# A change to a kernel

A Trainium2 kernel in Tile. Each change is traced through the code before it is run; then its result is given, and at the end why.

## The inputs

From the reference program:

~~~python
D_MODEL = 1024
BATCH = 1
SEQ = 512
DEPTH = 1
MEM_LEN = 256
EPS = 1e-6
GDN_HEADS = 4
GDN_DK = 128
GDN_DV = 128
GDN_CONV = 4
GDN_CHUNK = 64
QK_A = GDN_HEADS * GDN_DK
V_A = GDN_HEADS * GDN_DV
QKV_A = 2 * QK_A + V_A
CONV_CH = 512
CONV_K = 31
XA_HEADS = 4
XA_DH = 128
XA_W = XA_HEADS * XA_DH
N_BRANCH = 3
FFN_DIM = 2816
FFN_CONV = 3
IN_DIM = QKV_A + GDN_HEADS + GDN_HEADS + V_A + 2 * CONV_CH + XA_W + N_BRANCH * D_MODEL
kernel_name = "hybrid_gdn_conformer_xattn_block"
_drawn_inputs = setup_inputs
def setup_inputs(seed: int = 0) -> dict:
    key = jax.random.key(seed)
    ks = jax.random.split(key, 32)
    f32 = jnp.float32
    L = DEPTH
    def nrm(k, shape, fan_in):
        return jax.random.normal(k, shape, f32) * (fan_in ** -0.5)
    def gain(k, shape):
        return 1.0 + 0.02 * jax.random.normal(k, shape, f32)
    def bias(k, shape):
        return 0.02 * jax.random.normal(k, shape, f32)
    dt = jnp.exp(jax.random.uniform(ks[5], (L, GDN_HEADS), f32, math.log(1e-3), math.log(1e-1)))
    return {
        'x': jax.random.normal(ks[0], (BATCH, SEQ, D_MODEL), f32),
        'mem': jax.random.normal(ks[1], (BATCH, MEM_LEN, D_MODEL), f32),
        'norm_mix': gain(ks[2], (L, D_MODEL)),
        'w_in': nrm(ks[3], (L, D_MODEL, IN_DIM), D_MODEL),
        'gdn_conv_w': nrm(ks[4], (L, GDN_CONV, QKV_A), GDN_CONV),
        'gdn_dt_bias': dt + jnp.log(-jnp.expm1(-dt)),
        'gdn_a_log': jnp.log(jax.random.uniform(ks[6], (L, GDN_HEADS), f32, 1.0, 16.0)),
        'gdn_norm': gain(ks[7], (L, GDN_DV)),
        'w_gdn_out': nrm(ks[8], (L, V_A, D_MODEL), V_A),
        'cc_glu_b': bias(ks[9], (L, 2 * CONV_CH)),
        'cc_dw_w': nrm(ks[10], (L, CONV_K, CONV_CH), CONV_K),
        'cc_dw_b': bias(ks[11], (L, CONV_CH)),
        'cc_ln_w': gain(ks[12], (L, CONV_CH)),
        'cc_ln_b': bias(ks[13], (L, CONV_CH)),
        'w_cc_out': nrm(ks[14], (L, CONV_CH, D_MODEL), CONV_CH),
        'mem_norm': gain(ks[15], (L, D_MODEL)),
        'w_mem_kv': nrm(ks[16], (L, D_MODEL, 2 * XA_W), D_MODEL),
        'w_xa_out': nrm(ks[17], (L, XA_W, D_MODEL), XA_W),
        'gate_b': bias(ks[18], (L, N_BRANCH * D_MODEL)),
        'w_o': nrm(ks[19], (L, D_MODEL, D_MODEL), D_MODEL),
        'norm_ffn': gain(ks[20], (L, D_MODEL)),
        'w_up': nrm(ks[21], (L, D_MODEL, 2 * FFN_DIM), D_MODEL),
        'ffn_dw_w': nrm(ks[22], (L, FFN_CONV, FFN_DIM), FFN_CONV),
        'ffn_dw_b': bias(ks[23], (L, FFN_DIM)),
        'w_down': nrm(ks[24], (L, FFN_DIM, D_MODEL), FFN_DIM),
        'norm_final': gain(ks[25], (D_MODEL,)),
    }
def setup_inputs(seed=0):
    import zlib
    import numpy as np
    out = dict(_drawn_inputs(seed))
    spreads = {}
    factors = {'norm_mix': 4.114,
     'gdn_norm': 8.0,
     'cc_glu_b': 32.901,
     'cc_dw_b': 23.786,
     'cc_ln_w': 58.944,
     'cc_ln_b': 64.0,
     'mem_norm': 8.0,
     'gate_b': 8.0,
     'norm_ffn': 13.792,
     'ffn_dw_b': 19.186,
     'norm_final': 7.821}
    for name, (base, spread) in spreads.items():
        noise = np.random.default_rng([zlib.crc32(name.encode()), seed]).standard_normal(out[name].shape)
        drawn = base * np.exp(spread * noise) if base else spread * noise
        out[name] = __import__('jax').numpy.asarray(drawn.astype(out[name].dtype))
    for name, factor in factors.items():
        out[name] = (out[name] * factor).astype(out[name].dtype)
    return out
~~~

## The kernel

This version passes the check below.

~~~python
from collections import deque
from contextlib import ExitStack
import numpy as np
import concourse.bass as bass
import concourse.tile as tile
from concourse import mybir
from concourse._compat import with_exitstack
F32 = mybir.dt.float32
F32R = mybir.dt.float32r
AF = mybir.ActivationFunctionType
ALU = mybir.AluOpType
AX = mybir.AxisListType
P = 128
S = 512
LAG = 2
POOLC = (5, 6)
POOLX = ()
XQ = 4
WARM = 10
NSLOT = 72
D = 1024
KD = D // P
M = 256
H = 4
NT = S // P
F = 2816
NJ = F // P
EPS = 1e-6
SCALE = 128.0 ** -0.5
NEG = -1e30
_VEC = [("nmix", KD), ("nmem", KD), ("gconv", 12 * 4), ("gnorm", 1), ("glub", 8), ("dww", 4 * 31), ("dwb", 4),
        ("lnw", 4), ("lnb", 4), ("gateb", 24), ("nffn", KD), ("fdw", NJ * 3), ("fdb", NJ), ("nfin", KD),
        ("dt", H), ("alog", H), ("wab", KD * 8)]
VOFF, _o = {}, 0
for _n, _w in _VEC:
    VOFF[_n] = (_o, _w)
    _o += _w
NVEC = _o
_CM = [("ident", P), ("cum", P), ("suf", P), ("one", P), ("mid", P), ("neg", P), ("blk", P), ("par", 64), ("sel8", 8), ("sel4", 4), ("fold", 8)]
COFF, _o = {}, 0
for _n, _w in _CM:
    COFF[_n] = (_o, _w)
    _o += _w
NCM = _o
@with_exitstack
def hybrid_kernel(ctx: ExitStack, tc: tile.TileContext, xT, memT, wall, vecs, cms, yT):
    nc = tc.nc
    PS = bass.MemoryType.PSUM
    const = ctx.enter_context(tc.tile_pool(name="const", bufs=1))
    tp = ctx.enter_context(tc.tile_pool(name="tp", bufs=1))
    wraw = ctx.enter_context(tc.tile_pool(name="wraw", bufs=4))
    wsp = ctx.enter_context(tc.tile_pool(name="wsp", bufs=4))
    cp = ctx.enter_context(tc.tile_pool(name="cp", bufs=1))
    dp = ctx.enter_context(tc.tile_pool(name="dp", bufs=1, space=bass.MemoryType.DRAM))
    psm = ctx.enter_context(tc.tile_pool(name="psm", bufs=3, space=PS))
    psg = ctx.enter_context(tc.tile_pool(name="psg", bufs=4, space=PS))
    pss = ctx.enter_context(tc.tile_pool(name="pss", bufs=1, space=PS))
    ctx.enter_context(tc.manual_schedule(engines={mybir.EngineType.PE, mybir.EngineType.SP}))
    uid = [0]
    def nm(p):
        uid[0] += 1
        return f"{p}{uid[0]}"
    slots = deque(range(NSLOT))
    owner = {}
    low = [99]
    def T(shape=(P, S), dt=F32, n="t"):
        i = slots.popleft()
        low[0] = min(low[0], len(slots))
        t = tp.tile(list(shape), dt, name=nm(n), tag=f"slot{i}")
        owner[t.tensor.name] = i
        return t
    def free(*ts):
        for t in ts:
            slots.append(owner.pop(t.tensor.name))
    def C(shape, dt=F32, n="c"):
        return cp.tile(list(shape), dt, name=nm(n))
    def MM():
        return psm.tile([P, S], F32, name=nm("mm"), tag="mm")
    def G(shape=(P, S)):
        return psg.tile(list(shape), F32, name=nm("g"), tag="g")
    def SM(shape):
        return pss.tile(list(shape), F32, name=nm("sm"), tag="sm")
    V, A, G_, PE = nc.vector, nc.scalar, nc.gpsimd, nc.tensor
    def f(t):
        return t.bitcast(F32)
    def sl(t):
        return slice(t * P, (t + 1) * P)
    phases = {}
    def act(ph, out, in_, func, **kw):
        i = A.activation(out, in_, func, **kw)
        for j in phases.get(ph - 1, ()):
            tc.add_manual_dep(i.ins, j.ins.name,
                              mybir.DependencyInfo(mybir.DependencyClass.NoSync, mybir.DependencyReason.DATA),
                              reason="table phase")
        phases.setdefault(ph, []).append(i)
    def MNE(o, i, w):
        V.tensor_scalar(o, i, w, None, op0=ALU.mult)
    def split(src, hi, lo, scale=None, eng=V):
        if scale is None:
            A.copy(hi, src)
            eng.tensor_tensor(lo, src, f(hi), op=ALU.subtract)
        else:
            A.activation(hi, src, AF.Copy, scale=scale)
            V.scalar_tensor_tensor(lo, src, scale, f(hi), op0=ALU.mult, op1=ALU.subtract)
    def run(main, *bgs):
        cnt = [0.0] * len(bgs)
        for _ in main:
            for i, (g, period) in enumerate(bgs):
                cnt[i] += 1
                while cnt[i] >= period:
                    cnt[i] -= period
                    next(g, None)
    def drain(g):
        n = 0
        for _ in g:
            n += 1
        if n: print("drained", n)
    def chain(*gs):
        for g in gs:
            yield from g
    def rr(*gs):
        gs = list(gs)
        while gs:
            for g in list(gs):
                try:
                    next(g)
                    yield
                except StopIteration:
                    gs.remove(g)
    def pause(n):
        for _ in range(n):
            yield
    vec = const.tile([P, NVEC], F32, name="vec")
    cm = const.tile([P, NCM], F32, name="cm")
    mraw = [T((P, 2, M), n="mraw") for _ in range(4)]
    nc.sync.dma_start(vec[:, :2 * KD], vecs[:, :2 * KD])
    def vc(n, i=0, w=1):
        o = VOFF[n][0]
        return vec[:, o + i:o + i + w]
    def cmat(n):
        o, w = COFF[n]
        return cm[:, o:o + w]
    ident = cmat("ident")
    ones = const.tile([P, 1], F32, name="ones")
    V.memset(ones, 1.0)
    mhalf = const.tile([P, 16], F32, name="mhalf")
    G_.memset(mhalf, -0.5)
    warm = T(n="warm")
    V.memset(warm, 1.0)
    act(0, warm[:, :1], ones, AF.Exp)
    ps = G()
    for _ in range(WARM):
        PE.matmul(ps[:, :P], warm[:, P:2 * P], warm[:, :P], start=True, stop=True)
    free(warm)
    chunks = {}
    state = [0]
    AHEAD = 4
    pos = [4 * KD]
    def fetch(upto):
        while state[0] < min(upto, wall.shape[0]):
            c = state[0]
            raw = wraw.tile([P, 8 * P], F32, name=nm("raw"), tag="raw")
            n = 4 * P if c < 2 else 8 * P
            for o in range(0, 8 * P, n):
                nc.sync.dma_start(raw[:, o:o + n], wall[c][:, o:o + n])
            hi = wsp.tile([P, 8 * P], F32R, name=nm("whi"), tag="whi")
            lo = wsp.tile([P, 8 * P], F32R, name=nm("wlo"), tag="wlo")
            for o in range(0, 8 * P, n):
                c_ = slice(o, o + n)
                split(raw[:, c_], hi[:, c_], lo[:, c_], eng=G_ if c in POOLC else V)
            chunks[c] = (hi, lo)
            state[0] += 1
    def wtile(i, n=1):
        fetch(i // 8 + AHEAD)
        hi, lo = chunks[i // 8]
        o = (i % 8) * P
        return hi[:, o:o + n * P], lo[:, o:o + n * P]
    last = [None]
    def proj(ps, xh, xl, at=None):
        n = len(xh)
        for k in range(n):
            hi, lo = wtile(pos[0] if at is None else at + k)
            if at is None:
                pos[0] += 1
            PE.matmul(ps, hi, xh[k], start=(k == 0), stop=False)
            PE.matmul(ps, hi, xl[k], start=False, stop=False)
            last[0] = PE.matmul(ps, lo, xh[k], start=False, stop=(k == n - 1))
            yield
    def paced(ins):
        tc.add_manual_dep(ins.ins, last[0].ins.name,
                          mybir.DependencyInfo(mybir.DependencyClass.NoSync, mybir.DependencyReason.DATA),
                          reason="pace")
    def colsum(ps, sqs, ts):
        for t in ts:
            for i, s in enumerate(sqs):
                PE.matmul(ps[:, t:t + 1], s[:, sl(t)], ones, start=(i == 0), stop=(i == len(sqs) - 1))
    def invroot(dst, src, scale):
        n = dst.shape[1]
        t = C((P, n))
        V.tensor_scalar(t, src, float(scale), EPS, op0=ALU.mult, op1=ALU.add)
        G_.tensor_tensor(dst, t, mhalf[:, :n], op=ALU.pow)
    def bcast(ps, r, nt):
        for t in range(nt):
            PE.matmul(ps[:, sl(t)], r[:, t:t + 1].to_broadcast([P, P]), ident, start=True, stop=True)
    def rows(src, nt, nq, rt):
        hl = C((P, nt, 2 * nq), F32R)
        V.tensor_copy(hl[:, :, :nq], src)
        V.tensor_tensor(hl[:, :, nq:], src, f(hl[:, :, :nq]), op=ALU.subtract)
        yield from pause(1)
        ps = SM((P, S))
        for t in range(nt):
            PE.transpose(ps[:2 * nq, sl(t)], f(hl[:, t]), ident)
        A.copy(rt, ps[:2 * nq, :nt * P])
        yield
    def squares(tiles, add):
        acc = None
        for t in tiles:
            s = T(n="sq")
            A.activation(s, t, AF.Square)
            if acc is not None:
                add.tensor_tensor(s, s, acc, op=ALU.add)
                free(acc)
            acc = s
        return acc
    x = [T(n="x") for _ in range(KD)]
    mn = [T((P, 2, M), n="mn") for _ in range(4)]
    mh = [T((P, 2, M), F32R, n="mh") for _ in range(4)]
    ml = [T((P, 2, M), F32R, n="ml") for _ in range(4)]
    def load_mem(i):
        nc.sync.dma_start(mraw[i], memT[:, 2 * i:2 * i + 2])
        for k in range(2):
            MNE(mn[i][:, k], mraw[i][:, k], vc("nmem", 2 * i + k))
        split(mn[i], mh[i], ml[i])
    load_mem(0)
    fetch(1)
    load_mem(1)
    fetch(2)
    load_mem(2)
    load_mem(3)
    for k in range(KD):
        nc.sync.dma_start(x[k], xT[:, k])
        if k == XQ:
            fetch(3)
    nc.sync.dma_start(vec[:, 2 * KD:], vecs[:, 2 * KD:])
    nc.sync.dma_start(cm, cms)
    fetch(6)
    msq = squares([m.rearrange("p a b -> p (a b)") for m in mraw], G_)
    G_.tensor_tensor(msq[:, :M], msq[:, :M], msq[:, M:], op=ALU.add)
    free(*mraw)
    rm, rx = C((P, 2)), C((P, NT))
    rmb = T((P, M), n="rmb")
    hh, hl = [], []
    def memnorm():
        yield from pause(6)
        ps = SM((P, 2))
        colsum(ps, [msq], range(2))
        free(msq)
        invroot(rm, ps, 1.0 / D)
        yield from pause(5)
        ps = G((P, M))
        bcast(ps, rm, 2)
        V.tensor_copy(rmb, ps)
        yield
    def xnorm():
        xsq = [squares(x[:4], V), squares(x[4:], V)]
        yield from pause(11)
        ps = SM((P, NT))
        colsum(ps, xsq, range(NT))
        free(*xsq)
        invroot(rx, ps, 1.0 / D)
        yield from pause(2)
        ps = G()
        bcast(ps, rx, NT)
        for k in range(KD):
            t = T(n="h")
            V.scalar_tensor_tensor(t, x[k], vc("nmix", k), ps, op0=ALU.mult, op1=ALU.mult)
            a, b = T(dt=F32R, n="hh"), T(dt=F32R, n="hl")
            split(t, a, b, eng=G_ if k in POOLX else V)
            free(t, x[k])
            hh.append(a)
            hl.append(b)
        yield
    km = [(T((P, 2, M), F32R, n="kmh"), T((P, 2, M), F32R, n="kml")) for _ in range(2)]
    vm = [(T(dt=F32R, n="vmh"), T(dt=F32R, n="vml")) for _ in range(2)]
    def mem_kv():
        vps = [MM(), MM()]
        for k in range(KD):
            wh, wl = wtile(4 * k, 4)
            for m in range(2):
                a, b = mh[k // 2][:, k % 2, sl(m)], ml[k // 2][:, k % 2, sl(m)]
                PE.matmul(vps[m], a, wh, start=(k == 0), stop=False)
                PE.matmul(vps[m], a, wl, start=False, stop=False)
                PE.matmul(vps[m], b, wh, start=False, stop=(k == KD - 1))
                yield
        for m in range(2):
            t = T(n="vm")
            A.activation(t, vps[m], AF.Copy, scale=rm[:, m:m + 1])
            split(t, *vm[m], eng=G_)
            free(t)
        for h in range(H):
            ps = MM()
            yield from proj(ps[:, :M], [mh[k // 2][:, k % 2] for k in range(KD)],
                            [ml[k // 2][:, k % 2] for k in range(KD)])
            t = T((P, M), n="km")
            V.tensor_tensor(t, ps[:, :M], rmb, op=ALU.mult)
            split(t, *(a[:, h % 2] for a in km[h // 2]), eng=G_)
            free(t)
        free(rmb, *mn, *mh, *ml)
    wab = [T((P, 4, P), F32R, n="wab") for _ in range(2)]
    for i in range(2):
        wv = vc("wab", 32 * i, 32).rearrange("p (k c) -> p k c", c=8)
        G_.memset(f(wab[i]), 0.0)
        A.copy(wab[i][:, :, :8], wv)
        V.tensor_tensor(wab[i][:, :, 8:16], wv, f(wab[i][:, :, :8]), op=ALU.subtract)
    gm, gx = memnorm(), xnorm()
    next(gx)
    run(mem_kv(), (gm, 1), (gx, 1))
    drain(gx)
    def C16():
        return C((P, NT, H))
    beta = C16()
    edec = C((P, 3, NT, H))
    eg, ekd, egl = edec[:, 0], edec[:, 1], edec[:, 2]
    dec = [T((P, H, P), n="dec") for _ in range(NT)]
    grow = T((16, S), F32R, n="grow")
    sel8 = const.tile([16, 8], F32R, name="sel8")
    V.tensor_copy(sel8, cmat("sel8")[:16])
    sel4 = const.tile([8, 4], F32R, name="sel4")
    V.tensor_copy(sel4, cmat("sel4")[:8])
    ps_ab = MM()
    def rep(ap):
        return ap.unsqueeze(1).to_broadcast([P, NT, H])
    def proj_ab():
        for k in range(KD):
            w = wab[k // 4][:, k % 4]
            PE.matmul(ps_ab, w, hh[k], start=(k == 0), stop=False)
            PE.matmul(ps_ab, w, hl[k], start=False, stop=(k == KD - 1))
        free(*wab)
    def decay():
        abT = T((16, S), n="abT")
        V.tensor_copy(abT, ps_ab[:16])
        yield from pause(2)
        ps = SM((P, NT, 8))
        for t in range(NT):
            PE.matmul(ps[:, t], abT[:, sl(t)], cmat("fold")[:16], start=True, stop=True)
        free(abT)
        sa, sb, sc, sd = C16(), C16(), C16(), C16()
        ab = C((P, NT, 8))
        V.tensor_copy(ab, ps)
        ealog = C((P, H))
        act(0, ealog, vc("alog", 0, H), AF.Exp)
        V.tensor_tensor(sa, ab[:, :, :H], rep(vc("dt", 0, H)), op=ALU.add)
        V.scalar_tensor_tensor(sb, sa, -1.0, sa, op0=ALU.mult, op1=ALU.max)
        act(0, sb, sb, AF.Exp, scale=-1.0)
        V.tensor_scalar(sc, sb, 1.0, None, op0=ALU.add)
        V.scalar_tensor_tensor(sb, sc, -1.0, sb, op0=ALU.add, op1=ALU.subtract)
        V.reciprocal(sd, sc)
        V.tensor_tensor(sb, sb, sd, op=ALU.mult)
        act(0, sc, sc, AF.Ln)
        V.tensor_tensor(sc, sc, sb, op=ALU.subtract)
        V.scalar_tensor_tensor(sa, sa, 0.0, sc, op0=ALU.max, op1=ALU.add)
        V.scalar_tensor_tensor(sa, sa, -1.0, rep(ealog), op0=ALU.mult, op1=ALU.mult)
        act(0, beta, ab[:, :, H:], AF.Exp, scale=-1.0)
        V.tensor_scalar(beta, beta, 1.0, None, op0=ALU.add)
        V.reciprocal(beta, beta)
        yield from pause(8)
        ps = SM((P, 4, NT, H))
        for i, n in enumerate(("cum", "suf", "one", "mid")):
            PE.matmul(ps[:, i], cmat(n), sa, start=True, stop=True)
        act(0, edec, ps[:, :3], AF.Exp)
        mg = C((P, NT, 8))
        V.tensor_copy(mg[:, :, :H], ps[:, 3])
        V.tensor_copy(mg[:, :, H:], eg)
        yield from pause(3)
        yield from rows(mg, NT, 8, grow)
        yield from pause(2)
        for h in range(H):
            ps = G()
            PE.matmul(ps, sel8[:, h:h + 1].to_broadcast([16, P]), grow, start=True, stop=True)
            for t in range(NT):
                V.scalar_tensor_tensor(dec[t][:, h], ps[:, sl(t)], mg[:, t, h:h + 1], cmat("neg"),
                                       op0=ALU.subtract, op1=ALU.add)
            yield
        for t in range(NT):
            act(0, dec[t], dec[t], AF.Exp)
    qc = []
    def proj_qc():
        for h in range(H):
            ps = MM()
            yield from proj(ps, hh, hl)
            qh, ql = T(dt=F32R, n="qch"), T(dt=F32R, n="qcl")
            split(ps, qh, ql)
            qc.append((qh, ql))
    och, ocl = [None] * H, [None] * H
    pps = []
    def scores(hp):
        for t in range(NT):
            ps = G((P, 2, M))
            for i in range(2):
                qh, ql = qc[2 * hp + i]
                kh, kl = km[hp]
                PE.matmul(ps[:, i], qh[:, sl(t)], kh[:, i], start=True, stop=False)
                PE.matmul(ps[:, i], qh[:, sl(t)], kl[:, i], start=False, stop=False)
                PE.matmul(ps[:, i], ql[:, sl(t)], kh[:, i], start=False, stop=True)
            nmx = C((P, 2))
            V.tensor_reduce(nmx, ps, axis=AX.X, op=ALU.max)
            V.tensor_scalar(nmx, nmx, -SCALE, None, op0=ALU.mult)
            e, z = T((P, 2, M), n="e"), C((P, 2))
            for i in range(2):
                act(0, e[:, i], ps[:, i], AF.Exp, scale=SCALE, bias=nmx[:, i:i + 1], accum_out=z[:, i:i + 1])
            V.reciprocal(z, z)
            for i in range(2):
                V.tensor_scalar(e[:, i], e[:, i], z[:, i:i + 1], None, op0=ALU.mult)
            pps.append(e)
            yield
        free(*km[hp], *qc[2 * hp], *qc[2 * hp + 1])
    def mixmem(hp):
        for i in range(2):
            h = 2 * hp + i
            pT = [(T(dt=F32R, n="pTh"), T(dt=F32R, n="pTl")) for _ in range(2)]
            for m in range(2):
                ps = G()
                for t in range(NT):
                    PE.transpose(ps[:, sl(t)], pps[hp * NT + t][:, i, sl(m)], ident)
                split(ps, *pT[m])
                yield
            yield
            ps = G()
            for m in range(2):
                (vh, vl), (ph, pl) = vm[m], pT[m]
                PE.matmul(ps, vh[:, sl(h)], ph, start=(m == 0), stop=False)
                PE.matmul(ps, vh[:, sl(h)], pl, start=False, stop=False)
                PE.matmul(ps, vl[:, sl(h)], ph, start=False, stop=(m == 1))
            och[h], ocl[h] = T(dt=F32R, n="och"), T(dt=F32R, n="ocl")
            split(ps, och[h], ocl[h])
            for a in pT:
                free(*a)
            yield
        free(*pps[hp * NT:(hp + 1) * NT])
        if hp:
            for a in vm:
                free(*a)
    proj_ab()
    gd = decay()
    run(proj_qc(), (gd, 1))
    drain(gd)
    u, cc = [], []
    def proj_glu(part):
        for c in range(4):
            ps = MM()
            yield from proj(ps, hh, hl)
            t = T(n="u")
            if part == 0:
                A.activation(t, ps, AF.Identity, bias=vc("glub", c))
                u.append(t)
            else:
                act(1, t, ps, AF.Sigmoid, bias=vc("glub", 4 + c))
                V.tensor_tensor(u[c], u[c], t, op=ALU.mult)
                free(t)
    def conv31():
        for c in range(4):
            a = T(n="cc")
            cc.append(a)
            V.tensor_scalar(a, u[c], vc("dww", c * 31 + 30), vc("dwb", c), op0=ALU.mult, op1=ALU.add)
            yield
            for s in range(1, 31):
                paced(V.scalar_tensor_tensor(a[:, s:], u[c][:, :S - s], vc("dww", c * 31 + 30 - s), a[:, s:],
                                             op0=ALU.mult, op1=ALU.add))
                yield
            free(u[c])
    ga = chain(scores(0), scores(1), mixmem(0), mixmem(1))
    run(proj_glu(0), (ga, 1))
    drain(ga)
    run(proj_glu(1))
    def proj_conv(dst, c0):
        for c in range(c0, c0 + 4):
            ps = MM()
            yield from proj(ps, hh, hl)
            t = T(n="qkv")
            A.activation(t, ps, AF.Copy, scale=vc("gconv", c * 4 + 3))
            for s in range(1, 4):
                V.scalar_tensor_tensor(t[:, s:], ps[:, :S - s], vc("gconv", c * 4 + 3 - s), t[:, s:],
                                       op0=ALU.mult, op1=ALU.add)
            act(2, t, t, AF.Silu)
            dst.append(t)
    sz = []
    def proj_z():
        for h in range(H):
            ps = MM()
            yield from proj(ps, hh, hl)
            t = T(n="sz")
            act(2, t, ps, AF.Silu)
            sz.append(t)
    q, k_, v = [], [], []
    rq, rk = C16(), C16()
    kbc, kgc, kdc = C16(), C16(), C16()
    at = [T((P, H, P), n="at") for _ in range(NT)]
    qkm = []
    NB = P // 32
    d_in = dp.tile([NT * H * NB, 32 * P + 32], F32, name="d_in")
    d_out = dp.tile([NT * H * NB, 32, 2, 32], F32, name="d_out")
    tc32 = C((P, NT * H, 2, 32))
    def cb(c16, t):
        return c16[:, t].unsqueeze(2).to_broadcast([P, H, P])
    def l2(r, src):
        ps = SM((P, NT, H))
        for h in range(H):
            s = T(n="sq")
            A.activation(s, src[h], AF.Square)
            for t in range(NT):
                PE.matmul(ps[:, t, h:h + 1], s[:, sl(t)], ones, start=True, stop=True)
            free(s)
            yield
        invroot(r.rearrange("p t h -> p (t h)"), ps.rearrange("p t h -> p (t h)"), 1.0)
    def gdn_k():
        yield from l2(rk, k_)
        V.tensor_tensor(kbc, beta, rk, op=ALU.mult)
        V.tensor_tensor(kgc, kbc, eg, op=ALU.mult)
        V.tensor_tensor(kdc, ekd, rk, op=ALU.mult)
        yield from pause(6)
        krow = T((8, S), F32R, n="krow")
        yield from rows(kbc, NT, H, krow)
        yield from pause(2)
        kb = []
        for h in range(H):
            ps = G()
            PE.matmul(ps, sel4[:, h:h + 1].to_broadcast([8, P]), krow, start=True, stop=True)
            t = T(n="kb")
            V.tensor_tensor(t, k_[h], ps, op=ALU.mult)
            kb.append(t)
            yield
        free(krow)
        wr = d_in.rearrange("(t b) x -> t (b x)", t=NT * H)[:, :P * P].rearrange("t (p i) -> p t i", p=P)
        for t in range(NT):
            G_.tensor_tensor(dec[t], dec[t], cb(rk, t), op=ALU.mult)
            ps = G((P, H, P))
            for h in range(H):
                PE.matmul(ps[:, h], k_[h][:, sl(t)], kb[h][:, sl(t)], start=True, stop=True)
            V.tensor_tensor(at[t], ps, dec[t], op=ALU.mult)
            A.dma_start(wr[:, t * H:(t + 1) * H], at[t])
            yield
        free(*kb)
    def gdn_q():
        yield from l2(rq, q)
        for t in range(NT):
            ps = G((P, H, P))
            for h in range(H):
                PE.matmul(ps[:, h], k_[h][:, sl(t)], q[h][:, sl(t)], start=True, stop=True)
            o = T((P, H, P), n="qkm")
            V.tensor_tensor(o, ps, dec[t], op=ALU.mult)
            free(dec[t])
            qkm.append(o)
            yield
        for h in range(H):
            ps = G()
            PE.matmul(ps, sel8[:, H + h:H + h + 1].to_broadcast([16, P]), grow, start=True, stop=True)
            V.tensor_tensor(q[h], q[h], ps, op=ALU.mult)
            yield
        free(grow)
    def base_inverse():
        n = NT * H * NB
        blk = [T((n, 16, 32), n="blk") for _ in range(2)]
        ti = [T((n, 32, 16), n="ti") for _ in range(2)]
        rd = d_in[:, :32 * P].rearrange("q (j i) -> q j i", j=32)
        for a in range(2):
            A.dma_start(blk[a], rd[:, 16 * a:16 * a + 16, :32])
            G_.memset(ti[a], 0.0)
            G_.memset(ti[a].rearrange("p i c -> p (i c)")[:, 256 * a:256 * a + 256:17], 1.0)
        yield from pause(4)
        tmp = [T((n, S), n="tmp") for _ in range(2)]
        for j in range(31):
            for a, eng in enumerate((G_, V)):
                w, m = min(j + 1 - 16 * a, 16), 31 - j
                if w <= 0:
                    continue
                t = tmp[a][:, :m * w].rearrange("p (i c) -> p i c", c=w)
                eng.tensor_tensor(t, blk[j // 16][:, j % 16, j + 1:].unsqueeze(2).to_broadcast([n, m, w]),
                                  ti[a][:, j, :w].unsqueeze(1).to_broadcast([n, m, w]), op=ALU.mult)
                d = ti[a][:, j + 1:, :w]
                eng.tensor_tensor(d, d, t, op=ALU.subtract)
        free(*tmp, *blk)
        tit = [T((n, 16, 32), n="tit") for _ in range(2)]
        for a in (1, 0):
            V.tensor_copy(tit[a], ti[a].rearrange("p i c -> p c i"))
            A.dma_start(d_out[:, :, 0, 16 * a:16 * a + 16], ti[a])
            A.dma_start(d_out[:, 16 * a:16 * a + 16, 1], tit[a])
        free(*ti, *tit)
        A.dma_start(tc32.rearrange("p t a c -> p t (a c)"),
                    d_out.rearrange("(t b) i a c -> (b i) t (a c)", b=NB))
        yield
    tts, kds, kgs, vbs = [None] * NT, [None] * NT, [None] * NT, [None] * NT
    osq, oz = [], []
    st = [None]
    blkm = cmat("blk").rearrange("p (b c) -> p b c", c=32)
    parm = cmat("par").rearrange("p (b c) -> p b c", c=32)
    def invert(t):
        tc_ = tc32[:, t * H:(t + 1) * H]
        tm, tt_ = T((P, H, 64), n="tm"), T((P, H, P), n="tt")
        tts[t] = tt_
        G_.tensor_tensor(tm.rearrange("p h (b c) -> p h b c", c=32),
                         tc_[:, :, 0].unsqueeze(2).to_broadcast([P, H, 2, 32]),
                         parm.unsqueeze(1).to_broadcast([P, H, 2, 32]), op=ALU.mult)
        G_.tensor_tensor(tt_.rearrange("p h (b c) -> p h b c", c=32),
                         tc_[:, :, 1].unsqueeze(2).to_broadcast([P, H, NB, 32]),
                         blkm.unsqueeze(1).to_broadcast([P, H, NB, 32]), op=ALU.mult)
        lo = [slice(64 * p, 64 * p + 32) for p in range(2)]
        up = [slice(64 * p + 32, 64 * p + 64) for p in range(2)]
        ps = G((P, H, 32))
        for h in range(H):
            for a, b in zip(lo, up):
                PE.matmul(ps[b, h], at[t][a, h, b], tc_[a, h, 0], start=True, stop=True)
        m1 = T((P, H, 32), n="m1")
        for b in up:
            A.copy(m1[b], ps[b])
        yield
        px, py = G((P, H, 32)), G((P, H, 32))
        for h in range(H):
            for a, b in zip(lo, up):
                PE.matmul(px[b, h], tc_[b, h, 1], m1[b, h], start=True, stop=True)
                PE.matmul(py[a, h], m1[b, h], tc_[b, h, 1], start=True, stop=True)
        for a, b in zip(lo, up):
            V.tensor_scalar(tm[b, :, :32], px[b], -1.0, None, op0=ALU.mult)
            A.activation(tt_[a, :, b], py[a], AF.Copy, scale=-1.0)
        free(m1)
        yield
        a, b = slice(0, 64), slice(64, P)
        ps = G((P, H, 64))
        for h in range(H):
            PE.matmul(ps[b, h], at[t][a, h, b], tm[a, h], start=True, stop=True)
        m1 = T((P, H, 64), n="m1")
        A.copy(m1[b], ps[b])
        yield
        ps = G((P, H, 64))
        for h in range(H):
            PE.matmul(ps[a, h], m1[b, h], tt_[b, h, b], start=True, stop=True)
        V.tensor_scalar(tt_[a, :, b], ps[a], -1.0, None, op0=ALU.mult)
        free(tm, at[t], m1)
        yield
    def prep(t):
        ps = G((P, H, P))
        for h in range(H):
            PE.transpose(ps[:, h], k_[h][:, sl(t)], ident)
        if t < NT - 1:
            kds[t] = T((P, H, P), n="kd")
            V.tensor_tensor(kds[t], ps, cb(kdc, t), op=ALU.mult)
        if t:
            kgs[t] = T((P, H, P), n="kg")
            V.tensor_tensor(kgs[t], ps, cb(kgc, t), op=ALU.mult)
        yield
        ps = G((P, H, P))
        for h in range(H):
            PE.transpose(ps[:, h], v[h][:, sl(t)], ident)
        vbs[t] = T((P, H, P), n="vb")
        V.tensor_tensor(vbs[t], ps, cb(beta, t), op=ALU.mult)
        if t == NT - 1:
            free(*k_, *v)
        yield
    def scan(t):
        if t:
            ps = G((P, H, P))
            for h in range(H):
                PE.matmul(ps[:, h], kgs[t][:, h], tts[t][:, h], start=True, stop=True)
            nw = T((P, H, P), n="nw")
            A.activation(nw, ps, AF.Copy, scale=-1.0)
            free(kgs[t])
            yield
        ps = G((P, H, P))
        for h in range(H):
            PE.matmul(ps[:, h], tts[t][:, h], vbs[t][:, h], start=True, stop=(t == 0))
            if t:
                PE.matmul(ps[:, h], nw[:, h], st[0][:, h], start=False, stop=True)
        vn = T((P, H, P), n="vn")
        A.copy(vn, ps)
        free(tts[t], vbs[t])
        if t:
            free(nw)
        yield
        yield
        if t < NT - 1:
            ps = G((P, H, P))
            for h in range(H):
                PE.matmul(ps[:, h], kds[t][:, h], vn[:, h], start=True, stop=True)
            free(kds[t])
            sn = T((P, H, P), n="st")
            if t == 0:
                V.tensor_copy(sn, ps)
            else:
                for h in range(H):
                    V.scalar_tensor_tensor(sn[:, h], st[0][:, h], egl[:, t, h:h + 1], ps[:, h],
                                           op0=ALU.mult, op1=ALU.add)
            yield
        ps = G((P, H, P))
        for h in range(H):
            if t:
                PE.matmul(ps[:, h], st[0][:, h], q[h][:, sl(t)], start=True, stop=False)
            PE.matmul(ps[:, h], vn[:, h], qkm[t][:, h], start=(t == 0), stop=True)
        s = T((P, H, P), n="sq")
        A.activation(s, ps, AF.Square)
        osq.append(s)
        for h in range(H):
            if t == 0:
                oz.append(T(n="oz"))
            V.tensor_tensor(oz[h][:, sl(t)], ps[:, h], sz[h][:, sl(t)], op=ALU.mult)
        free(vn, qkm[t])
        if t:
            free(st[0])
        if t < NT - 1:
            st[0] = sn
        else:
            free(*q, *sz)
        yield
    oah, oal = [], []
    def out_norm():
        ps = SM((P, NT, H))
        for t in range(NT):
            for h in range(H):
                PE.matmul(ps[:, t, h:h + 1], osq[t][:, h], ones, start=True, stop=True)
            free(osq[t])
            if t % 2 == 0:
                yield
        rqs, ro = C16(), C16()
        V.tensor_scalar(rqs, rq, SCALE, None, op0=ALU.mult)
        V.tensor_tensor(ro, ps, rqs, op=ALU.mult)
        V.tensor_tensor(ro, ro, rqs, op=ALU.mult)
        rof = ro.rearrange("p t h -> p (t h)")
        invroot(rof, rof, 1.0 / P)
        V.tensor_tensor(ro, ro, rqs, op=ALU.mult)
        yield from pause(5)
        orow = T((8, S), F32R, n="orow")
        yield from rows(ro, NT, H, orow)
        yield from pause(2)
        for h in range(H):
            ps = G()
            PE.matmul(ps, sel4[:, h:h + 1].to_broadcast([8, P]), orow, start=True, stop=True)
            V.scalar_tensor_tensor(oz[h], oz[h], vc("gnorm"), ps, op0=ALU.mult, op1=ALU.mult)
            a, b = T(dt=F32R, n="oah"), T(dt=F32R, n="oal")
            split(oz[h], a, b)
            free(oz[h])
            oah.append(a)
            oal.append(b)
            yield
        free(orow)
    gc = conv31()
    run(proj_conv(k_, 4), (gc, 3))
    gk = gdn_k()
    run(proj_conv(q, 0), (gk, 1.3), (gc, 4))
    gq = chain(gk, base_inverse(), gdn_q())
    run(proj_conv(v, 8), (gq, 1), (gc, 4))
    gp = chain(gq, prep(0), prep(1))
    run(proj_z(), (chain(pause(8), gp), 2), (gc, 1.5))
    gi = chain(gp, pause(8), rr(invert(0), invert(1)), rr(invert(2), invert(3), chain(scan(0), prep(2), prep(3))),
               scan(1), pause(1), scan(2), pause(1), scan(3), pause(1), out_norm())
    mg_ = [None] * KD
    def branch(br, yh, yl, add):
        sgs = []
        for o in range(KD + LAG):
            if o < KD:
                ps = MM()
                yield from proj(ps, hh, hl)
                sg = T(n="sg")
                act(3, sg, ps, AF.Sigmoid, bias=vc("gateb", br * KD + o))
                sgs.append(sg)
            o -= LAG
            if o >= 0:
                if not yh:
                    raise RuntimeError("branch input")
                sg = sgs[o]
                ps = MM()
                yield from proj(ps, yh, yl)
                V.tensor_tensor(sg, sg, ps, op=ALU.mult)
                if mg_[o] is None:
                    mg_[o] = sg
                else:
                    add.tensor_tensor(mg_[o], mg_[o], sg, op=ALU.add)
                    free(sg)
        free(*yh, *yl)
    run(branch(2, och, ocl, G_), (gi, 1.6), (gc, 1.3))
    uh, ul = [], []
    def addup(ts):
        s = T(n="s")
        V.tensor_tensor(s, ts[0], ts[1], op=ALU.add)
        for t in ts[2:]:
            V.tensor_tensor(s, s, t, op=ALU.add)
        return s
    def lnorm():
        s = addup(cc)
        yield from pause(6)
        ps = SM((P, NT))
        colsum(ps, [s], range(NT))
        free(s)
        mu = C((P, NT))
        V.tensor_scalar(mu, ps, 1.0 / 512, None, op0=ALU.mult)
        yield from pause(2)
        ps = G()
        bcast(ps, mu, NT)
        for c in range(4):
            V.tensor_tensor(cc[c], cc[c], ps, op=ALU.subtract)
        s = squares(cc, V)
        yield from pause(10)
        ps = SM((P, NT))
        colsum(ps, [s], range(NT))
        free(s)
        rl = C((P, NT))
        invroot(rl, ps, 1.0 / 512)
        yield from pause(4)
        ps = G()
        bcast(ps, rl, NT)
        for c in range(4):
            V.tensor_tensor(cc[c], cc[c], ps, op=ALU.mult)
            sg = T(n="sg")
            act(3, sg, cc[c], AF.Sigmoid, scale=vc("lnw", c), bias=vc("lnb", c))
            A.activation(cc[c], cc[c], AF.Identity, scale=vc("lnw", c), bias=vc("lnb", c))
            V.tensor_tensor(cc[c], cc[c], sg, op=ALU.mult)
            a, b = T(dt=F32R, n="uh"), T(dt=F32R, n="ul")
            split(cc[c], a, b)
            free(cc[c], sg)
            uh.append(a)
            ul.append(b)
        yield
    gl = chain(gc, pause(30), lnorm())
    run(branch(0, oah, oal, G_), (gi, 1), (gl, 1))
    run(branch(1, uh, ul, V), (gl, 1))
    drain(gl)
    free(*hh, *hl)
    mgh, mgl = [], []
    for o in range(KD):
        a, b = T(dt=F32R, n="mgh"), T(dt=F32R, n="mgl")
        split(mg_[o], a, b)
        free(mg_[o])
        mgh.append(a)
        mgl.append(b)
    fh, fl, x1 = [], [], []
    fsq = [None]
    def proj_o():
        for o in range(KD):
            t = T(n="x1")
            nc.sync.dma_start(t, xT[:, o])
            ps = MM()
            yield from proj(ps, mgh, mgl)
            V.tensor_tensor(t, t, ps, op=ALU.add)
            x1.append(t)
            a, b = T(dt=F32R, n="fh"), T(dt=F32R, n="fl")
            split(t, a, b, vc("nffn", o))
            fh.append(a)
            fl.append(b)
            s = T(n="sq")
            A.activation(s, t, AF.Square)
            if o == 0:
                fsq[0] = s
            else:
                V.tensor_tensor(fsq[0], fsq[0], s, op=ALU.add)
                free(s)
    run(proj_o())
    free(*mgh, *mgl)
    rf = C((P, NT))
    rfb = T(n="rfb")
    def fnorm():
        yield from pause(5)
        ps = SM((P, NT))
        colsum(ps, fsq, range(NT))
        free(*fsq)
        invroot(rf, ps, 1.0 / D)
        yield from pause(5)
        ps = G()
        bcast(ps, rf, NT)
        V.tensor_copy(rfb, ps)
        yield
    ah, al = [], []
    def ffn_up():
        for j in range(NJ):
            ps = MM()
            yield from proj(ps, fh, fl)
            pv = G()
            gv = proj(pv, fh, fl)
            for _ in range(8 if j == 0 else 1):
                next(gv)
                yield
            g = T(n="fg")
            V.tensor_tensor(g, ps, rfb, op=ALU.mult)
            c = T(n="fc")
            A.activation(c, g, AF.Identity, scale=vc("fdw", 3 * j + 2), bias=vc("fdb", j))
            for s in (1, 2):
                V.scalar_tensor_tensor(c[:, s:], g[:, :S - s], vc("fdw", 3 * j + 2 - s), c[:, s:],
                                       op0=ALU.mult, op1=ALU.add)
            act(4, c, c, AF.Silu)
            free(g)
            G_.tensor_tensor(c, c, rfb, op=ALU.mult)
            yield from gv
            V.tensor_tensor(c, c, pv, op=ALU.mult)
            if j == NJ - 1:
                free(*fh, *fl)
            a, b = T(dt=F32R, n="ah"), T(dt=F32R, n="al")
            split(c, a, b)
            free(c)
            ah.append(a)
            al.append(b)
    gf = fnorm()
    run(ffn_up(), (gf, 1))
    nsq = [None, None]
    HS = S // 2
    def ffn_down():
        for o in range(KD - 1):
            ps = MM()
            yield from proj(ps, ah, al)
            V.tensor_tensor(x1[o], x1[o], ps, op=ALU.add)
            s = T(n="sq")
            A.activation(s, x1[o], AF.Square)
            if o == 0:
                nsq[0] = s
            else:
                V.tensor_tensor(nsq[0], nsq[0], s, op=ALU.add)
                free(s)
            A.activation(x1[o], x1[o], AF.Copy, scale=vc("nfin", o))
    rn = C((P, NT))
    def final_norm(t0, t1):
        c, n = slice(t0 * P, t1 * P), t1 - t0
        ps = SM((P, NT))
        colsum(ps, nsq, range(t0, t1))
        invroot(rn[:, t0:t1], ps[:, t0:t1], 1.0 / D)
        yield from pause(4)
        ps = G((P, n * P))
        bcast(ps, rn[:, t0:t1], n)
        w = 4 // n
        for o in range(0, KD, w):
            y = T((P, w, n * P), n="y")
            for k in range(w):
                if o + k == KD - 1:
                    V.scalar_tensor_tensor(y[:, k], x1[o + k][:, c], vc("nfin", o + k), ps, op0=ALU.mult, op1=ALU.mult)
                else:
                    V.tensor_tensor(y[:, k], x1[o + k][:, c], ps, op=ALU.mult)
            (nc.sync if o // w % 2 else A).dma_start(yT[o:o + w, :, c].rearrange("o p c -> p o c"), y)
        yield
    nsq[1] = T(n="sq")
    def last_tile(t0, t1):
        c, n = slice(t0 * P, t1 * P), (t1 - t0) * P
        ps = MM()
        yield from proj(ps[:, :n], [t[:, c] for t in ah], [t[:, c] for t in al], at=pos[0])
        V.tensor_tensor(x1[KD - 1][:, c], x1[KD - 1][:, c], ps[:, :n], op=ALU.add)
        A.activation(nsq[1][:, c], x1[KD - 1][:, c], AF.Square)
    run(ffn_down())
    run(last_tile(0, 2))
    run(last_tile(2, 4), (chain(pause(4), final_norm(0, 2)), 1))
    drain(final_norm(2, 4))
    print('low', low)
def _tiles(w):
    k, n = w.shape
    return w.reshape(k // P, P, n // P, P).transpose(2, 0, 1, 3).reshape(-1, P, P)
def _cols(v):
    return np.asarray(v).reshape(-1, P).T
def _layout(i):
    g = {n: np.asarray(a) for n, a in i.items()}
    w = g["w_in"][0]
    ab, z, glu, qc, gate = 1536, 1544, 2056, 3080, 3592
    kv = g["w_mem_kv"][0]
    parts = [kv[:, 512:].reshape(KD, P, 4, P).transpose(0, 2, 1, 3).reshape(-1, P, P), _tiles(kv[:, :512])]
    parts += [_tiles(w[:, qc:qc + 512]), _tiles(w[:, glu:glu + 1024]), _tiles(w[:, 512:1024]),
              _tiles(w[:, :512]), _tiles(w[:, 1024:1536])]
    def mixed(br, wo):
        a = _tiles(w[:, gate + br * D:gate + (br + 1) * D]).reshape(KD, 8, P, P)
        b = _tiles(wo).reshape(KD, 4, P, P)
        seq = []
        for o in range(KD + LAG):
            seq += ([a[o]] if o < KD else []) + ([b[o - LAG]] if o >= LAG else [])
        return np.concatenate(seq)
    parts.append(_tiles(w[:, z:z + 512]))
    parts.append(mixed(2, g["w_xa_out"][0]))
    parts.append(mixed(0, g["w_gdn_out"][0]))
    parts.append(mixed(1, g["w_cc_out"][0]))
    parts.append(_tiles(g["w_o"][0]))
    up = g["w_up"][0]
    a = np.stack([_tiles(up[:, :F]).reshape(NJ, 8, P, P), _tiles(up[:, F:]).reshape(NJ, 8, P, P)], 1)
    parts.append(a.reshape(-1, P, P))
    parts.append(_tiles(g["w_down"][0]))
    wall = np.concatenate(parts)
    wall = wall.reshape(-1, 8, P, P).transpose(0, 2, 1, 3).reshape(-1, P, 8 * P)
    cw = g["gdn_conv_w"][0]
    dw = g["cc_dw_w"][0]
    fw = g["ffn_dw_w"][0]
    def taps(c):
        k, n = c.shape
        return c.reshape(k, n // P, P).transpose(2, 1, 0).reshape(P, -1)
    vec = {"nmix": _cols(g["norm_mix"][0]), "nmem": _cols(g["mem_norm"][0]), "gconv": taps(cw),
           "gnorm": _cols(g["gdn_norm"][0]), "glub": _cols(g["cc_glu_b"][0]), "dww": taps(dw),
           "dwb": _cols(g["cc_dw_b"][0]), "lnw": _cols(g["cc_ln_w"][0]), "lnb": _cols(g["cc_ln_b"][0]),
           "gateb": _cols(g["gate_b"][0]), "nffn": _cols(g["norm_ffn"][0]), "fdw": taps(fw),
           "fdb": _cols(g["ffn_dw_b"][0]), "nfin": _cols(g["norm_final"]),
           "dt": np.broadcast_to(g["gdn_dt_bias"][0], (P, H)), "alog": np.broadcast_to(g["gdn_a_log"][0], (P, H)),
           "wab": w[:, ab:ab + 8].reshape(KD, P, 8).transpose(1, 0, 2).reshape(P, -1)}
    vecs = np.concatenate([vec[n] for n, _ in _VEC], 1)
    r = np.arange(P)
    row, col = r[:, None], r[None, :]
    def sel(n):
        return (row % n == np.arange(n)[None, :]).astype(np.float32)
    c = {"ident": np.eye(P), "cum": row <= col, "suf": row > col, "one": np.ones((P, P)),
         "mid": ((row >= 64) & (row <= col)).astype(np.float32) - ((row < 64) & (row > col)),
         "neg": np.where(col >= row, 0.0, NEG), "blk": row // 32 == col // 32,
         "par": row // 32 % 2 == np.arange(64)[None, :] // 32, "sel8": sel(8), "sel4": sel(4), "fold": sel(8)}
    cms = np.concatenate([np.asarray(c[n], np.float32) for n, _ in _CM], 1)
    xT = g["x"][0].T.reshape(KD, P, S).transpose(1, 0, 2)
    memT = g["mem"][0].T.reshape(KD, P, M).transpose(1, 0, 2)
    return {"xT": xT, "memT": memT, "wall": wall, "vecs": vecs, "cms": cms}
_INS = ["xT", "memT", "wall", "vecs", "cms"]
def kernel(**inputs):
    import concourse.bacc as _bacc
    from concourse.bass_utils import run_bass_kernel_spmd as _run
    nc = _bacc.Bacc("TRN2", target_bir_lowering=False, num_devices=1)
    lay = _layout(inputs)
    arrays, args = {}, []
    for name in _INS:
        a = np.ascontiguousarray(lay[name])
        arrays[name] = a
        args.append(nc.dram_tensor(name, a.shape, mybir.dt.from_np(a.dtype), kind="ExternalInput").ap())
    args.append(nc.dram_tensor("yT", (KD, P, S), F32, kind="ExternalOutput").ap())
    with tile.TileContext(nc, schedule_with_timeline_sim=True) as tc:
        hybrid_kernel(tc, *args)
    r = _run(nc, [arrays], core_ids=[0])
    y = r.results[0]["yT"]
    return np.ascontiguousarray(y.reshape(D, S).T).reshape(1, S, D)
~~~

## The check

Each version is built for the chip and then run in the instruction-level simulator with its race detector on. The run must end, and the outputs must be finite and agree with the reference within bounds. A version can fail by a data race, a semaphore race, a deadlock, NaN or inf, wrong values, a read of memory that it has not written, or a refusal by the build. The simulator fills memory that was never written with NaN and refuses most reads of bytes that still belong to an earlier tile. Tile gives a tile its slot at its first write; tiles of one tag take their slots in the order in which the code first writes them, while other ready work may be reordered; a deadlock over slots is found when the kernel is built.

## Change 1, to the kernel above

~~~diff
--- before.py
+++ after.py
@@ -14,8 +14,13 @@
 S = 512
 LAG = 2
 POOLC = (5, 6)
-POOLX = ()
-XQ = 4
+POOLX = (2, 5)
+XQ = 3
+XV = 4
+KA = 1
+PM = 6
+PX = 11
+PX2 = 2
 WARM = 10
 NSLOT = 72
 D = 1024
@@ -237,13 +242,18 @@
     fetch(2)
     load_mem(2)
     load_mem(3)
+    fetch(XV)
+    xh = [T(dt=F32R, n="xh") for _ in range(KD)]
+    xl = [T(dt=F32R, n="xl") for _ in range(KD)]
     for k in range(KD):
         nc.sync.dma_start(x[k], xT[:, k])
+        split(x[k], xh[k], xl[k], vc("nmix", k))
         if k == XQ:
-            fetch(3)
+            fetch(5)
+    nc.sync.dma_start(cm[:, :P], cms[:, :P])
+    fetch(6)
     nc.sync.dma_start(vec[:, 2 * KD:], vecs[:, 2 * KD:])
-    nc.sync.dma_start(cm, cms)
-    fetch(6)
+    nc.sync.dma_start(cm[:, P:], cms[:, P:])
     msq = squares([m.rearrange("p a b -> p (a b)") for m in mraw], G_)
     G_.tensor_tensor(msq[:, :M], msq[:, :M], msq[:, M:], op=ALU.add)
     free(*mraw)
@@ -251,7 +261,7 @@
     rmb = T((P, M), n="rmb")
     hh, hl = [], []
     def memnorm():
-        yield from pause(6)
+        yield from pause(PM)
         ps = SM((P, 2))
         colsum(ps, [msq], range(2))
         free(msq)
@@ -261,29 +271,33 @@
         bcast(ps, rm, 2)
         V.tensor_copy(rmb, ps)
         yield
+    rxb = T(n="rxb")
     def xnorm():
-        xsq = [squares(x[:4], V), squares(x[4:], V)]
-        yield from pause(11)
+        xsq = squares(x, V)
+        yield from pause(PX)
         ps = SM((P, NT))
-        colsum(ps, xsq, range(NT))
-        free(*xsq)
+        colsum(ps, [xsq], range(NT))
+        free(xsq)
         invroot(rx, ps, 1.0 / D)
-        yield from pause(2)
+        yield from pause(PX2)
         ps = G()
         bcast(ps, rx, NT)
+        V.tensor_copy(rxb, ps)
+        yield
         for k in range(KD):
             t = T(n="h")
-            V.scalar_tensor_tensor(t, x[k], vc("nmix", k), ps, op0=ALU.mult, op1=ALU.mult)
+            V.scalar_tensor_tensor(t, x[k], vc("nmix", k), rxb, op0=ALU.mult, op1=ALU.mult)
             a, b = T(dt=F32R, n="hh"), T(dt=F32R, n="hl")
             split(t, a, b, eng=G_ if k in POOLX else V)
             free(t, x[k])
             hh.append(a)
             hl.append(b)
-        yield
+            yield
     km = [(T((P, 2, M), F32R, n="kmh"), T((P, 2, M), F32R, n="kml")) for _ in range(2)]
     vm = [(T(dt=F32R, n="vmh"), T(dt=F32R, n="vml")) for _ in range(2)]
-    def mem_kv():
+    def mem_v():
         vps = [MM(), MM()]
+        pos[0] = 4 * KD
         for k in range(KD):
             wh, wl = wtile(4 * k, 4)
             for m in range(2):
@@ -297,7 +311,10 @@
             A.activation(t, vps[m], AF.Copy, scale=rm[:, m:m + 1])
             split(t, *vm[m], eng=G_)
             free(t)
-        for h in range(H):
+    def mem_k():
+        for h in range(H):
+            if h == KA:
+                proj_ab()
             ps = MM()
             yield from proj(ps[:, :M], [mh[k // 2][:, k % 2] for k in range(KD)],
                             [ml[k // 2][:, k % 2] for k in range(KD)])
@@ -312,10 +329,6 @@
         G_.memset(f(wab[i]), 0.0)
         A.copy(wab[i][:, :, :8], wv)
         V.tensor_tensor(wab[i][:, :, 8:16], wv, f(wab[i][:, :, :8]), op=ALU.subtract)
-    gm, gx = memnorm(), xnorm()
-    next(gx)
-    run(mem_kv(), (gm, 1), (gx, 1))
-    drain(gx)
     def C16():
         return C((P, NT, H))
     beta = C16()
@@ -327,18 +340,20 @@
     V.tensor_copy(sel8, cmat("sel8")[:16])
     sel4 = const.tile([8, 4], F32R, name="sel4")
     V.tensor_copy(sel4, cmat("sel4")[:8])
-    ps_ab = MM()
+    ps_ab = []
     def rep(ap):
         return ap.unsqueeze(1).to_broadcast([P, NT, H])
     def proj_ab():
+        ps_ab.append(MM())
         for k in range(KD):
             w = wab[k // 4][:, k % 4]
-            PE.matmul(ps_ab, w, hh[k], start=(k == 0), stop=False)
-            PE.matmul(ps_ab, w, hl[k], start=False, stop=(k == KD - 1))
+            PE.matmul(ps_ab[0], w, hh[k], start=(k == 0), stop=False)
+            PE.matmul(ps_ab[0], w, hl[k], start=False, stop=(k == KD - 1))
         free(*wab)
     def decay():
+        yield from pause(8 * KA)
         abT = T((16, S), n="abT")
-        V.tensor_copy(abT, ps_ab[:16])
+        V.tensor_copy(abT, ps_ab[0][:16])
         yield from pause(2)
         ps = SM((P, NT, 8))
         for t in range(NT):
@@ -383,14 +398,6 @@
             yield
         for t in range(NT):
             act(0, dec[t], dec[t], AF.Exp)
-    qc = []
-    def proj_qc():
-        for h in range(H):
-            ps = MM()
-            yield from proj(ps, hh, hl)
-            qh, ql = T(dt=F32R, n="qch"), T(dt=F32R, n="qcl")
-            split(ps, qh, ql)
-            qc.append((qh, ql))
     och, ocl = [None] * H, [None] * H
     pps = []
     def scores(hp):
@@ -440,10 +447,26 @@
         if hp:
             for a in vm:
                 free(*a)
-    proj_ab()
+    qc = []
+    def proj_qc():
+        for h in range(H):
+            ps = MM()
+            yield from proj(ps, xh, xl)
+            t = T(n="qc")
+            V.tensor_tensor(t, ps, rxb, op=ALU.mult)
+            qh, ql = T(dt=F32R, n="qch"), T(dt=F32R, n="qcl")
+            split(t, qh, ql, eng=G_)
+            free(t)
+            qc.append((qh, ql))
+        free(*xh, *xl)
+    gm, gx = memnorm(), xnorm()
+    next(gx)
+    run(mem_v(), (gm, 1), (gx, 1))
+    run(proj_qc(), (gx, 1))
+    drain(gx)
+    free(rxb)
     gd = decay()
-    run(proj_qc(), (gd, 1))
-    drain(gd)
+    run(mem_k(), (gd, 1))
     u, cc = [], []
     def proj_glu(part):
         for c in range(4):
@@ -468,7 +491,7 @@
                                              op0=ALU.mult, op1=ALU.add))
                 yield
             free(u[c])
-    ga = chain(scores(0), scores(1), mixmem(0), mixmem(1))
+    ga = chain(gd, scores(0), scores(1), mixmem(0), mixmem(1))
     run(proj_glu(0), (ga, 1))
     drain(ga)
     run(proj_glu(1))
@@ -952,8 +975,8 @@
     w = g["w_in"][0]
     ab, z, glu, qc, gate = 1536, 1544, 2056, 3080, 3592
     kv = g["w_mem_kv"][0]
-    parts = [kv[:, 512:].reshape(KD, P, 4, P).transpose(0, 2, 1, 3).reshape(-1, P, P), _tiles(kv[:, :512])]
-    parts += [_tiles(w[:, qc:qc + 512]), _tiles(w[:, glu:glu + 1024]), _tiles(w[:, 512:1024]),
+    parts = [kv[:, 512:].reshape(KD, P, 4, P).transpose(0, 2, 1, 3).reshape(-1, P, P)]
+    parts += [_tiles(w[:, qc:qc + 512]), _tiles(kv[:, :512]), _tiles(w[:, glu:glu + 1024]), _tiles(w[:, 512:1024]),
               _tiles(w[:, :512]), _tiles(w[:, 1024:1536])]
     def mixed(br, wo):
         a = _tiles(w[:, gate + br * D:gate + (br + 1) * D]).reshape(KD, 8, P, P)
~~~

### Trace

1. Hunks in order.
- Constants: `POOLX = (2, 5)`, `XQ = 3`, and new `XV`, `KA = 1`, `PM`, `PX`, `PX2`.
- Load section: `fetch(XV)`, 16 new slot tiles `xh`/`xl`, a split per `x[k]`, `fetch(5)` at k==3, and `cm` loaded in two column parts.
- `memnorm`: `pause(PM)`, still 6.
- `xnorm`: one sum of squares, new slot tile `rxb`, and a yield per k.
- `mem_kv` becomes `mem_v` and `mem_k`; `mem_k` calls `proj_ab()` at h==1.
- `ps_ab` becomes a list filled inside `proj_ab`; `decay` pauses 8 first.
- `proj_qc` reads `xh`/`xl`, scales by `rxb`, and splits on GpSimd.
- Run order is now mem_v, qc, k. `drain(gd)` goes, and `ga` starts with `gd`.
- `_layout`: the qc tiles move in front of the k tiles.

2. Do weights still match their consumers? `wall` now holds tiles 0-31 for v, 32-63 for qc, 64-95 for k, 96 onward for glu. `mem_v` reads `wtile(4 * k, 4)`, so 0-31, and sets `pos[0] = 4 * KD` = 32. `proj_qc` takes 4×8 and reaches 64; `mem_k` takes 4×8 and reaches 96; `proj_glu` follows. The inner order of `_tiles` is k within n, as `proj` walks it. The streams agree.

3. Does the arithmetic hold? Formerly q came from x·nmix·rx. Now `split(x[k], xh[k], xl[k], vc("nmix", k))` gives hi + lo = x·nmix, and `V.tensor_tensor(t, ps, rxb, op=ALU.mult)` multiplies each token column by rx. `bcast` puts r of token j in column j on every partition, and `ps` is [dims, tokens], so a column factor commutes with the contraction over D. Rounding stays of the same size. `xsq` sums all eight squares, and `colsum(ps, [xsq], ...)` has one start/stop matmul per column. Equal results up to fp32 order.

4. Who writes the early operands? `nmix` lies in `vec[:, 0:8]`, covered by the first DMA of `2 * KD` columns. `ident` is `cm[:, :P]`, since "ident" is first in `_CM`; that DMA precedes both `bcast` calls. `sel8`, `sel4`, `fold` and the masks are in `cm[:, P:]`, whose DMA is written before `V.tensor_copy(sel8, ...)`. `wab` is in the rest of `vec`, loaded before the `wab` loop reads it. No unwritten read.

5. Does the slot deque run empty? A `popleft` on an empty deque would stop the build. Live: mraw 4, x 8 (12), mn/mh/ml 12 (24), xh/xl 16 (40). msq peaks at 42 and leaves 41; freeing mraw gives 37. rmb 38, rxb 39, km 43, vm 47, wab 49, dec 53, grow 54. xsq peaks at 56 and leaves 55. msq freed: 54; xsq freed: 53. Each hh turn adds 2 and removes x[k], so +1 net: 61 after eight. qc adds 2 per head with one temporary: 61, 63, 65, 67, and the last head peaks at 70, below 72. `free(*xh, *xl)` then leaves 53, and freeing rxb 52. `mem_k` and `decay` add a few. Two slots spare at the tightest point.

6. Does that count depend on generator timing? `next(gx)` uses pause 1 of 11. In `mem_v`, 16 steps: steps 1-10 are pauses; step 11 does the colsum and frees xsq; step 12 pauses; step 13 does `bcast` and `rxb`; steps 14-16 are k=0,1,2. In `proj_qc`, steps 1-5 are k=3..7. The first `rxb` read of `proj_qc` is emitted after head 0's eighth yield, so its writer precedes it. `gm`: six pauses, step 7 colsum, step 12 `bcast` into `rmb`, before `mem_k` reads it. All hold.

7. Does `decay` read `ps_ab[0]` before it exists? In `mem_k`, head 0 gives 8 yields, matched by the 8 pauses of `8 * KA`. Then h==1 calls `proj_ab()`, which appends the bank and issues 16 matmuls; head 1's first yield follows, and only then does `gd`'s ninth step emit `V.tensor_copy(abT, ps_ab[0][:16])`. `hh` is complete by `drain(gx)`. `decay` yields 8+2+8+3+2+2+4 = 29 times and its thirtieth step ends it, within the 32 steps of `mem_k`, so dropping `drain(gd)` loses nothing; `chain(gd, ...)` would cover it anyhow.

8. Can PE or SP, held in program order, wait on something later? SP order: x0-x3, chunk 4, x4-x7, ident, chunk 5, rest of vec, rest of cm. Raw chunk 4 needs raw slot 0, released by chunk 0's split, which needs only its earlier DMA; chunk 5 needs chunk 1's split likewise. Chunk 4's hi/lo writes wait for PE's k=0,1 in `mem_v`, and PE needs chunk 4 only in `proj_qc`. Raw chunk 8 waits for chunk 4's split, and PE reaches chunk 8 later still. PE visits chunks 0-3, 4-7, 8-11 monotonically. Even if the rest-of-vec DMA waited for every earlier reader of `vec`, those readers, the `nmem` multiplies and the x splits, need only DMAs ahead on SP. No cycle.

9. PSUM: three mm banks. `vps` takes two, released by ACT after `rm`, whose colsum is earlier on PE. qc banks are released by V after `rxb`, whose bcast is also earlier. `ps_ab` takes one bank, released by the abT copy; only head 3 of `mem_k` must wait for it, and that copy depends on nothing later. Single bank `sm`: memnorm's tile is drained by V before xnorm's colsum reuses it. Each tile owns its bank, and groups that share a tile run one after another, each stopped before the next starts, so no start flag meets an open group.

10. Engine legality. GpSimd splits in qc and for k=2,5 take `t` in SBUF, so no GpSimd operand is in PSUM, which the Trainium skill's PSUM page forbids. `V.tensor_tensor(t, ps, rxb)` has a single PSUM input. Two SBUF inputs all start at partition 0. The scaled split has the form already used with `nffn`.

11. Are frees placed after last uses? `x[k]` goes after its hh product, with its x split and square emitted earlier. `rxb` goes after `proj_qc` and `drain(gx)`. `xh`/`xl` go after head 3. `wab` goes inside `proj_ab`. `mn`, `mh`, `ml`, `rmb` go at the end of `mem_k`. `qc` is late-bound and defined before `proj_qc` runs. Table phases: every act(0) is emitted before the first act(1), because `drain(ga)` precedes `proj_glu(1)`.

12. Weighing: the riskiest points are the slot peak of 70 of 72 and the new `ps_ab[0]` read, closed by `yield from pause(8 * KA)` against the eight yields of head 0. No fault remains from the printed lines, so the forecast is a pass, with residual doubt about slot waits under reordering.

Verdict before the run: it passes the check (chance of passing: 87 in 100).

### Result

The version passed the check.

## Why change 1 passed

A near version read memory that it had not written, or went out of bounds:

~~~text
RuntimeError: Attempt to read data for psum tensor mm86_276 (id: 2) accessed memory that's potentially conflicting with
  - mm146_510 (line 83, id: 11)
~~~

From that version to this one:

~~~diff
--- before.py
+++ after.py
@@ -341,16 +341,18 @@
     sel4 = const.tile([8, 4], F32R, name="sel4")
     V.tensor_copy(sel4, cmat("sel4")[:8])
-    ps_ab = MM()
+    ps_ab = []
     def rep(ap):
         return ap.unsqueeze(1).to_broadcast([P, NT, H])
     def proj_ab():
+        ps_ab.append(MM())
         for k in range(KD):
             w = wab[k // 4][:, k % 4]
-            PE.matmul(ps_ab, w, hh[k], start=(k == 0), stop=False)
-            PE.matmul(ps_ab, w, hl[k], start=False, stop=(k == KD - 1))
+            PE.matmul(ps_ab[0], w, hh[k], start=(k == 0), stop=False)
+            PE.matmul(ps_ab[0], w, hl[k], start=False, stop=(k == KD - 1))
         free(*wab)
     def decay():
+        yield from pause(8 * KA)
         abT = T((16, S), n="abT")
-        V.tensor_copy(abT, ps_ab[:16])
+        V.tensor_copy(abT, ps_ab[0][:16])
         yield from pause(2)
         ps = SM((P, NT, 8))
~~~

The easiest place to break is the read of `ps_ab` in `decay`. `run` advances `gd` once per yield of `mem_k`, and `proj_ab()` is only called at `if h == KA:`, after head 0's 8 yields. `yield from pause(8 * KA)` holds the copy until step 9, when the 16 matmuls into `ps_ab[0]` are already issued, so the read is ordered behind its writer.

The near version lacks that pause and creates `ps_ab = MM()` early. There the first step of `gd` issues `V.tensor_copy(abT, ps_ab[:16])` after head 0's first yield, before any write of that tile. Counting the names handed out by `nm` makes `mm86` this early `ps_ab`, and `mm146` the bank of head 2 in `proj_qc`. The refused read thus touched a bank that, by the message, could still hold another tile.

The rule comes from the checker's stated behaviour: a tile gets its slot at its first write, and most reads of bytes that still belong to an earlier tile are refused. A read issued ahead of the first write has no producer to wait for. Appending inside `proj_ab` also makes an early read fail on an empty list (not run). Weight order, the 70-of-72 slot peak and the SP order hold as well.

On a chip. No chip run of this version is shown, and a pass in the simulator leaves that open.

The trace in hindsight. The forecast was right. Step 7 decided it: it asked whether `decay` reads `ps_ab[0]` before it exists and closed it with head 0's 8 yields against `8 * KA` pauses, the very point where the near version failed. Recounted: `decay` yields 8+2+8+3+2+2+4 = 29, within the 32 steps of `mem_k`. The slot count of step 5 also recounts to a peak of 70 of 72, and the `xnorm` and `memnorm` steps of step 6 fall where it says. The pass settles, for the simulator, the residual doubt in step 12 about slot waits under reordering.

To carry over. When a producer moves into another generator, count the yields up to its first write against the pauses before the consumer's read, because a tile read that is issued before its first write has no producer to wait for.
